# A change to a kernel

A Trainium2 kernel in Tile for eight cores. Each change is traced through the code before it is run; then its result is given, and at the end why.

## The inputs

From the reference program:

~~~python
D_MODEL = 1024
BATCH = 1
SEQ = 256
DEPTH = 2
HEAD_DIM = 64
A_HEADS = D_MODEL // 256
A_VDIM = 2 * HEAD_DIM
A_QK_WIDTH = A_HEADS * 2 * HEAD_DIM
A_V_WIDTH = A_HEADS * A_VDIM
B_HEADS = D_MODEL // 128
B_WIDTH = B_HEADS * HEAD_DIM
IN_WIDTH = 2 * A_QK_WIDTH + A_V_WIDTH + 3 * B_WIDTH
MIX_WIDTH = A_V_WIDTH + B_WIDTH
D_FF = 2816
GRID_W = 64
NA_ROWS = 8
NA_COLS = 16
POOL_WINDOWS = (2, 4, 8, 16)
POOL_GROUPS = 4
POOL_GROUP_DIM = D_MODEL // POOL_GROUPS
ROPE_THETA = 10000.0
Q_BLOCK = 128
EPS = 1e-6
N_MOD = 9
N_EVEN = (DEPTH + 1) // 2
N_ODD = DEPTH // 2
NEG_INF = -1e30
kernel_name = "hybrid_diffattn_natten_pool_macaron_adaln"
_drawn_inputs = setup_float32
def setup_float32(seed: int = 0) -> dict:
    key = jax.random.key(0)
    ks = jax.random.split(key, 17)
    def nrm(k, shape, s):
        return jax.random.normal(k, shape, jnp.float32) * s
    return {
        "x": nrm(ks[0], (BATCH, SEQ, D_MODEL), 1.0),
        "c": nrm(ks[1], (BATCH, D_MODEL), 1.0),
        "ada_w": nrm(ks[2], (DEPTH, D_MODEL, N_MOD * D_MODEL), 0.02),
        "ada_b": nrm(ks[3], (DEPTH, N_MOD * D_MODEL), 0.02),
        "norm_g": 1.0 + nrm(ks[4], (DEPTH, 3, D_MODEL), 0.02),
        "ff_w13": nrm(ks[5], (DEPTH, 2, D_MODEL, 2 * D_FF), D_MODEL ** -0.5),
        "ff_w2": nrm(ks[6], (DEPTH, 2, D_FF, D_MODEL), D_FF ** -0.5),
        "w_in": nrm(ks[7], (N_EVEN, D_MODEL, IN_WIDTH), D_MODEL ** -0.5),
        "w_out": nrm(ks[8], (N_EVEN, MIX_WIDTH, D_MODEL), MIX_WIDTH ** -0.5),
        "a_qk_norm": 1.0 + nrm(ks[9], (N_EVEN, 2, HEAD_DIM), 0.02),
        "a_lambda": nrm(ks[10], (N_EVEN, 4, HEAD_DIM), 0.1),
        "a_subln": 1.0 + nrm(ks[11], (N_EVEN, A_VDIM), 0.02),
        "b_qk_norm": 1.0 + nrm(ks[12], (N_EVEN, 2, HEAD_DIM), 0.02),
        "b_rpb": nrm(ks[13], (N_EVEN, B_HEADS, 2 * NA_ROWS - 1, 2 * NA_COLS - 1), 0.1),
        "pool_w": nrm(ks[14], (N_ODD, POOL_GROUPS, POOL_GROUP_DIM, POOL_GROUP_DIM), POOL_GROUP_DIM ** -0.5),
        "pool_b": nrm(ks[15], (N_ODD, D_MODEL), 0.02),
        "pool_scale": 1.0 + nrm(ks[16], (N_ODD, D_MODEL), 0.1),
    }
def setup_float32(seed=0):
    import zlib
    import numpy as np
    out = dict(_drawn_inputs(seed))
    spreads = {}
    factors = {'norm_g': 5.25,
     'a_qk_norm': 8.0,
     'a_lambda': 4.857,
     'a_subln': 35.273,
     'b_qk_norm': 8.0,
     'b_rpb': 25.105,
     'pool_b': 54.131,
     'pool_scale': 3.188}
    for name, (base, spread) in spreads.items():
        noise = np.random.default_rng([zlib.crc32(name.encode()), seed]).standard_normal(out[name].shape)
        drawn = base * np.exp(spread * noise) if base else spread * noise
        out[name] = __import__('jax').numpy.asarray(drawn.astype(out[name].dtype))
    for name, factor in factors.items():
        out[name] = (out[name] * factor).astype(out[name].dtype)
    return out
def setup_inputs():
    return {k: jnp.asarray(v).astype(jnp.bfloat16) for k, v in setup_float32(0).items()}
~~~

## The kernel

This version passes the check below. Parts that the changes do not touch are left out, as marked.

~~~python
import math
import ml_dtypes
import numpy as np
import concourse.bass as bass
from concourse import mybir
BF = mybir.dt.bfloat16
HF = mybir.dt.float16
F32 = mybir.dt.float32
I32 = mybir.dt.int32
ACTF = mybir.ActivationFunctionType
ALU = mybir.AluOpType
AX = mybir.AxisListType
GROUPS = [list(range(8))]
D = 1024
FF = 2816
FS = 352
EPS = 1e-6
LAMBDA_INIT = 0.8 - 0.6 * math.exp(-0.3 * 0)
ALL8 = ("core_a", "core_b", "hbm")
RQ_MAGIC = float(0x5f300000)
RC, RB, RA = 0.446156423405954, -3.11184801402922, 4.3533157433952905
def input_shard_spec():
    return {
        "c": (None, ALL8),
        "ada_w": (None, ALL8, None),
        "ff_w2": (None, None, ALL8, None),
        "b_rpb": (None, ALL8, None, None),
    }
def _tables():
# ... lines 30 to 40 left out
    cs = np.clip(col - 8, 0, 48)
# ... lines 42 to 61 left out
    for g, w in enumerate((2, 4, 8, 16)):
        P = np.zeros((256, 256), np.float32)
# ... lines 64 to 73 left out
def kernel(tc, ins, outs):
    with tc.sbuf_pool(name="const", bufs=1) as cp, tc.sbuf_pool(name="work", bufs=2) as wp, \
            tc.psum_pool(name="psum", bufs=1) as pp, \
            tc.tile_pool(name="dscr", bufs=1, space=bass.MemoryType.DRAM) as dp:
        with tc.manual_schedule():
            _body(tc, ins, outs, cp, wp, pp, dp)
def _body(tc, ins, outs, cp, wp, pp, dp):
    nc = tc.nc
    V, S, G, T = nc.vector, nc.scalar, nc.gpsimd, nc.tensor
    def ct(name, shape, dt=BF, tag=None):
        return cp.tile(list(shape), dt, name=name, tag=tag or name)
    PB = {"ff": 3, "w2": 2, "sm": 2, "wm": 1}
    def ps(tag, shape=(128, 512), dt=F32):
        return pp.tile(list(shape), dt, name="ps_" + tag, tag=tag, bufs=PB[tag])
    pid = nc.sync.partition_id()
    ha = pid // 2
    recv = {n: [ct(f"rv_{n}{j}", [128, 1024], HF) for j in range(2)] for n in ("f00", "mix", "f01", "f10", "f11")}
# ... lines 91 to 99 left out
    ident = ct("ident", [128, 128])
# ... lines 101 to 106 left out
    ada = [cp.tile([128, 9216], BF, name=f"ada{l}", tag=f"big{l}") for l in range(2)]
# ... lines 108 to 112 left out
    w13 = [cp.tile([128, 8, 2, FS], BF, name=f"w13_{i}", tag=f"w13_{i}") for i in range(2)]
    w2 = [cp.tile([128, 3, 1024], BF, name=f"w2_{i}", tag=f"w2_{i}") for i in range(2)]
    win = ct("win", [128, 8, 576])
    wo_a = ct("wo_a", [128, 1024])
    wo_b = ct("wo_b", [64, 1024])
# ... lines 118 to 120 left out
    pace, depth = [], [7]
    def ld(out, in_):
        d = nc.sync.dma_start(out=out, in_=in_)
        if len(pace) >= depth[0]:
            after(d, pace[-depth[0]])
        pace.append(d)
        return d
    def after(d, dep):
        tc.add_manual_dep(d.ins, dep.ins.name, mybir.DependencyInfo(mybir.DependencyClass.Sync, mybir.DependencyReason.DATA), reason="pace the loads")
    def reuse(i):
        if i == 2:
            w13.append(cp.tile([128, 8, 2, FS], BF, name="w13_2", tag="w13_0"))
            w2.append(cp.tile([128, 3, 1024], BF, name="w2_2", tag="w2_0"))
        else:
            t = cp.tile([128, 9216], BF, name="w_3", tag="big0")
            w13.append(t[:, 0:5632].rearrange("p (k a n) -> p k a n", k=8, a=2))
            w2.append(t[:, 5632:8704].rearrange("p (k n) -> p k n", k=3))
    def load_w13(i, dep=None):
        l, s = divmod(i, 2)
        src = ins["ff_w13"][l, s].rearrange("(k p) n -> p k n", p=128)
        for k in range(0, 8, 2):
            for ab in range(2):
                d = ld(out=w13[i][:, k:k + 2, ab, :], in_=src[:, k:k + 2, bass.ds(pid * FS + ab * FF, FS)])
                if dep is not None:
                    after(d, dep)
                    dep = None
    def load_w2(i, dep=None):
        l, s = divmod(i, 2)
        src = ins["ff_w2"][l, s]
        for f in range(3):
            m = min(128, FS - f * 128)
            d = ld(out=w2[i][0:m, f, :], in_=src[f * 128:f * 128 + m, :])
            if dep is not None:
                after(d, dep)
                dep = None
    def load_ada(l, a, b):
        for s in range(a, b, 768):
            e = min(b, s + 768)
            ld(out=ada[l][:, s:e], in_=ins["ada_w"][l, :, s:e])
    V.memset(rp[:], 0.0)
    scr = dp.tile([7, 64, 128], BF, name="rscr")
    def bias_chain(step):
        if step == 0:
            ld(out=rp[:, 48:79], in_=ins["b_rpb"][0, 0, 4:11, :])
        elif step == 1:
            ld(out=scr[:], in_=rp[:].unsqueeze(1).broadcast_to([7, 64, 128]))
        else:
            sap = scr[:]
            for n in range(2):
                for h in range(2):
                    off = sap.offset + (3 - 2 * n - h) * 8192 + 63
                    ld(out=bias[h * 64:(h + 1) * 64, n, :, :], in_=bass.AP(sap.tensor, off, [[127, 64], [8192, 4], [1, 64]]))
# ... lines 173 to 175 left out
    ld(out=ident[:], in_=d_id[:, :])
    load_ada(0, 0, 2048)
    ld(out=adab[0][:], in_=ins["ada_b"][0, :].rearrange("(a b) -> a b", b=128))
    ld(out=rows[0:48, :], in_=ins["norm_g"][:, :, :].rearrange("l n (k c) -> (l n k) c", c=128))
    bias_chain(0)
    load_w13(0)
    ld(out=xo[:], in_=x[bass.ds(pid * 32, 32), :])
    load_w2(0)
    bias_chain(1)
    load_ada(0, 2048, 5120)
    bias_chain(2)
    ld(out=cB[:], in_=d_cb[:, :])
    ld(out=rt[:], in_=d_rt[bass.ds(pid, 1), :, :].rearrange("o p f -> (o p) f"))
    depth[0] = 5
    wsrc = ins["w_in"][0].rearrange("(k p) n -> p k n", p=128)
    wcols = ((128, 128, ha * 128 + 512), (0, 128, ha * 128), (256, 64, pid * 64 + 1536), (320, 64, pid * 64 + 2048), (384, 128, ha * 128 + 1024), (512, 64, pid * 64 + 2560))
    def load_win(cols, dep=None):
        for o, n, c in cols:
            for k in range(0, 8, 4):
                d = ld(out=win[:, k:k + 4, o:o + n], in_=wsrc[:, k:k + 4, bass.ds(c, n)])
                if dep is not None:
                    after(d, dep)
                    dep = None
    def load_v(dep):
        load_win(wcols[4:], dep)
    load_win(wcols[:4])
    ones = ct("ones", [128, 128], HF)
    V.memset(ones[:], 1.0)
    wrm = ct("wrm", [128, 512], HF)
    V.memset(wrm[:], 0.0)
    sqh = [ct(f"sqh{j}", [128, 6, 65], F32) for j in range(2)]
    for j in range(2):
        V.memset(sqh[j][:, :, 64:65], 64 * EPS / 256)
    sel = cB[:, 0:16]
    epsc = cB[:, 16:32]
    maskB = cB[:, 32:96]
    PERM0 = 96
    def warm(n):
        p = ps("wm")
        for _ in range(n):
            T.matmul(p[:], wrm[:, 0:128], wrm[:], start=True, stop=True)
    def rsqrt(src, n, tag, sb=False):
        np_ = src.shape[0]
        def w(nm):
            return wp.tile([128, n], F32, name=f"rq_{tag}_{nm}", tag=f"rq_{tag}_{nm}")[0:np_, :]
        y, t, u = w("y"), w("t"), w("u")
        V.tensor_scalar(y[:].bitcast(I32), src.bitcast(I32), -0.5, RQ_MAGIC, ALU.mult, ALU.add)
        if n == 1 and sb:
            V.scalar_tensor_tensor(t[:], y[:], src, y[:], ALU.mult, ALU.mult)
        else:
            V.tensor_tensor(t[:], y[:], src, ALU.mult)
            V.tensor_tensor(t[:], t[:], y[:], ALU.mult)
        V.scalar_tensor_tensor(u[:], t[:], RB, t[:], ALU.add, ALU.mult)
        V.scalar_tensor_tensor(y[:], u[:], RA, y[:], ALU.add, ALU.mult)
        return y
    def late_loads():
        load_ada(0, 5120, 9216)
        ld(out=wo_a[:], in_=ins["w_out"][0, bass.ds(ha * 128, 128), :])
        ld(out=wo_b[:], in_=ins["w_out"][0, bass.ds(pid * 64 + 512, 64), :])
        depth[0] = 6
        load_w13(1)
        load_w2(1)
        load_ada(1, 0, 9216)
    def later_loads():
        reuse(2)
        load_w13(2)
    def later2(dep):
        load_w2(2, dep)
        for g in range(4):
            ld(out=pw[:, g], in_=ins["pool_w"][0, g].rearrange("(i p) o -> p i o", p=128))
        ld(out=pm[:].rearrange("p j g t -> p (j g t)"), in_=d_pm[bass.ds(pid, 1), :, :].rearrange("o p f -> (o p) f"))
    def later3(dep):
        reuse(3)
        load_w13(3, dep)
        load_w2(3)
    with tc.collective(replica_groups=GROUPS, shared_outs=shared, sems=38) as cc:
        sems = list(cc.sems)
        def xgather(dst, src, pat):
            sem = sems.pop(0)
            inc = cc.remote_dma_broadcast_einops(dst, src, remote_sem=sem, repeat=pat)
            cc.wait_inc(sem, inc, acquire=[dst])
        def xscatter(dst, src):
            sem = sems.pop(0)
            inc = cc.remote_dma_broadcast_einops(dst[:], src, remote_sem=sem, rearrange="R (S t) c -> S (R t) c")
            cc.wait_inc(sem, inc, acquire=[dst[:]])
        cond = ct("cond", [128, 1], HF)
        S.activation(cond[:], cvec[:], ACTF.Silu)
        mod = [ct(f"mod{l}", [128, 72], F32) for l in range(2)]
        identh = ct("identh", [128, 128], HF)
        id8 = ct("id8", [128, 128], HF)
        mpt = {}
        def mods_mm(name, l, c0, c1, cp_=V.tensor_copy):
            n = c1 - c0
            p = ps("sm")
            T.matmul(p[:, 0:n], adab[l][:, :], id8[0:72, c0:c1], start=True, stop=False, skip_group_check=True)
            for i in range(n):
                m = c0 + i
                T.matmul(p[:, i:i + 1], ada[l][:, m * 128:(m + 1) * 128], cond[:], start=False, stop=True, skip_group_check=True)
            part = ct(f"mp_{name}", [128, n], F32)
            cp_(out=part[:], in_=p[:, 0:n])
            xgather(agm[name][:], part[:], "R p f -> S p R f")
        def mods_part(l, c0, c1):
            if c0 == 0:
                mpt[0] = ps("wm")
                T.matmul(mpt[0][:, 0:72], adab[l][:, :], id8[0:72, 0:72], start=True, stop=False, skip_group_check=True)
            for m in range(c0, c1):
                T.matmul(mpt[0][:, m:m + 1], ada[l][:, m * 128:(m + 1) * 128], cond[:], start=False, stop=True, skip_group_check=True)
        def mods_send(name):
            part = ct(f"mp_{name}", [128, 72], F32)
            V.tensor_copy(out=part[:], in_=mpt[0][:, 0:72])
            xgather(agm[name][:], part[:], "R p f -> S p R f")
        def mods_red(name, l, c0, c1):
            V.tensor_reduce(out=mod[l][:, c0:c1], in_=agm[name][:].rearrange("p r n -> p n r"), axis=AX.X, op=ALU.add)
        g32 = ct("g32", [128, 48], F32)
        def gs_of(l, i):
            t = ct(f"gs{l}{i}", [128, 8], F32)
            V.scalar_tensor_tensor(t[:], mod[l][:, (3 * i + 1) * 8:(3 * i + 2) * 8], 1.0, g32[:, (l * 3 + i) * 8:(l * 3 + i + 1) * 8], ALU.add, ALU.mult)
            return t
        def sh_of(l, i):
            return mod[l][:, 3 * i * 8:3 * i * 8 + 8]
        def gate_of(l, i, f=0.5):
            t = ct(f"gt{l}{i}", [128, 8], F32)
            V.tensor_scalar(t[:], mod[l][:, (3 * i + 2) * 8:(3 * i + 3) * 8], f, None, ALU.mult)
            return t
        warm(12)
        h1 = ct("h1", [128, 8, 256], HF)
# ... lines 302 to 310 left out
        V.tensor_copy(out=identh[:], in_=ident[:])
# ... lines 312 to 314 left out
        p = ps("sm")
# ... lines 316 to 321 left out
            p = ps(("w2", "ff")[k % 2], (128, 256), HF)
# ... lines 323 to 337 left out
        xr = [ct(f"xr{j}", [128, 8, 16], F32) for j in range(2)]
        gt, w2p, gB = {}, {}, []
        bbt = {}
        fst = {}
        def f13(i, j, f, rhs, tag=None):
            if f == 0:
                gt[i, j] = wp.tile([128, 3, 128], HF, name="gff")
                if tag and j == 0:
                    bbt[i] = wp.tile([128, 3, 2], F32, name="bb")
            m = min(128, FS - f * 128)
            w = 129 if tag and j == 0 else 128
            p = ps("ff")
            for ab in range(2):
                for k in range(8):
                    T.matmul(p[0:m, ab * 256:ab * 256 + w], w13[i][:, k, ab, f * 128:f * 128 + m], rhs(j, k), start=(k == 0), stop=(k == 7))
            s = wp.tile([128, 128], HF, name="silu", bufs=3)
            pv = p[0:m].rearrange("p (a n) -> p a n", a=2)
            if tag:
                bb = bbt[i]
                if j == 0:
                    V.tensor_copy(out=bb[0:m, f, :], in_=pv[:, :, 128])
                u = wp.tile([128, 2, 128], HF, name="uff", bufs=3)
                yb = agy[tag][j][0:m].rearrange("p r t -> p (r t)").unsqueeze(1).broadcast_to([m, 2, 128])
                lastx[0] = V.tensor_tensor(u[0:m], pv[:, :, 0:128], yb, ALU.mult)
                S.activation(s[0:m, :], u[0:m, 0], ACTF.Silu, bias=bb[0:m, f, 0:1])
                fst[f] = (s, u)
            else:
                S.activation(s[0:m, :], pv[:, 0, 0:128], ACTF.Silu)
                V.tensor_tensor(gt[i, j][0:m, f, :], s[0:m, :], pv[:, 1, 0:128], ALU.mult)
        def f13g(i, j, f):
            m = min(128, FS - f * 128)
            s, u = fst[f]
            V.scalar_tensor_tensor(gt[i, j][0:m, f, :], u[0:m, 1], bbt[i][0:m, f, 1:2], s[0:m, :], ALU.add, ALU.mult)
        def w2mm(i, j, fs):
            if fs[0] == 0:
                w2p[i, j] = [ps("w2"), ps("w2")]
            for f in fs:
                m = min(128, FS - f * 128)
                for h in range(2):
                    wv = w2[i][0:m, f, h * 512:(h + 1) * 512]
                    T.matmul(w2p[i, j][h][:], gt[i, j][0:m, f, :], wv, start=(f == 0), stop=(f == 2))
        def w2ev(i, j, tag):
            part = wp.tile([128, 1024], HF, name="part", bufs=3)
            if i == 3:
                for h in range(2):
                    c = slice(h * 512, (h + 1) * 512)
                    V.tensor_tensor(part[:, c], w2p[i, j][h][:], gB[0][:, c], ALU.mult)
                xscatter(recv[tag][j], part[:])
                return
            V.tensor_copy(out=part[:, 0:512], in_=w2p[i, j][0][:])
            d = S.copy(part[:, 512:1024], w2p[i, j][1][:])
            xscatter(recv[tag][j], part[:])
            return d
        def bck(v):
            return v.unsqueeze(2).broadcast_to([128, 8, 16])
        nst, xgo, lastx = {}, {}, [None]
        def fold(l, i, gate, gs, E=V):
            t = ct(f"ggs{l}{i}", [128, 8], F32)
            E.tensor_tensor(t[:], gate, gs, ALU.mult)
            return t
        def shift_col(tag, sh):
            V.tensor_copy(out=agh[tag][0][:, 1024:1032], in_=sh)
        def prep(j, gs, add=None, E=G):
            xgo[j] = wp.tile([128, 8, 16], F32, name="xgo")
            if add is not None:
                E.tensor_tensor(xr[j][:], xr[j][:], bck(add), ALU.add)
            E.tensor_tensor(xgo[j][:], xr[j][:], bck(gs), ALU.mult)
        def upd_mm(j, tag):
            p = ps("sm")
            for k in range(8):
                T.matmul(p[:, k * 16:(k + 1) * 16], recv[tag][j][:, k * 128:(k + 1) * 128], sel, start=True, stop=True)
            return p[:, 0:128].rearrange("p (k t) -> p k t", k=8)
        def upd(j, p, gate, ggs, tag):
            t = wp.tile([128, 8, 16], F32, name="utg")
            V.tensor_tensor(t[:], p, bck(ggs), ALU.mult)
            tmp = wp.tile([128, 8, 16], F32, name="utmp")
            V.tensor_tensor(tmp[:], p, bck(gate), ALU.mult)
            xg = wp.tile([128, 16, 8], HF, name="nh", bufs=3)
            lastx[0] = V.tensor_tensor(xg[:].rearrange("p t k -> p k t"), t[:], xgo[j][:], ALU.add)
            if tag:
                xgather(agh[tag][j][:, 0:1024].rearrange("p (r f) -> p r f", r=8), xg[:].rearrange("p t k -> p (t k)"), "R p f -> S p R f")
            V.tensor_tensor(xr[j][:], xr[j][:], tmp[:], ALU.add)
            nrm_sq(j)
            return xg
        def nrm_sq(j):
            sq = wp.tile([128, 8, 16], BF, name="nsq")
            S.activation(sq[:], xr[j][:], ACTF.Square)
            nst[j] = sq
        def upd_h(j, gate, gs):
            p = upd_mm(j, "f00")
            tmp = wp.tile([128, 8, 16], F32, name="utmp")
            V.tensor_tensor(tmp[:], p, bck(gate), ALU.mult)
            V.tensor_tensor(xr[j][:], xr[j][:], tmp[:], ALU.add)
            nrm_sq(j)
            xgo[j] = wp.tile([128, 8, 16], F32, name="xgo")
            V.tensor_tensor(xgo[j][:], xr[j][:], bck(gs), ALU.mult)
        def nrm_h(j, sh):
            y = nrm_y(j)
            V.tensor_tensor(xgo[j][:], xgo[j][:], y[:].unsqueeze(1).broadcast_to([128, 8, 16]), ALU.mult)
            h = wp.tile([128, 16, 8], HF, name="nh", bufs=3)
            lastx[0] = V.tensor_tensor(h[:].rearrange("p t k -> p k t"), xgo[j][:], bck(sh), ALU.add)
            xgather(agh["mix"][j][:, 0:1024].rearrange("p (r f) -> p r f", r=8), h[:].rearrange("p t k -> p (t k)"), "R p f -> S p R f")
        def nrm_y(j):
            sq = nst[j]
            p = ps("sm")
            T.matmul(p[:, 0:16], ones[:], epsc, start=True, stop=False)
            for k in range(8):
                T.matmul(p[:, 0:16], ones[:], sq[:, k, :], start=False, stop=(k == 7))
            return rsqrt(p[:, 0:16], 16, "n")
        def nrm_bc(j, tag):
            xgather(agy[tag][j][:], nrm_y(j)[:], "R p f -> S p R f")
        def nrm_tok(j):
            sq = nst[j]
            p = ps("sm")
            T.matmul(p[0:16, 0:1], epsc, ones[:, 0:1], start=True, stop=False)
            for k in range(8):
                T.matmul(p[0:16, 0:1], sq[:, k, :], ones[:, 0:1], start=False, stop=(k == 7))
            return rsqrt(p[0:16, 0:1], 1, "t", True)
        def rhs_of(tag):
            return lambda j, k: agh[tag][j][:, k:(1032 if j == 0 else 1024):8]
        def nat(t, j):
            return t.rearrange("p (s jj t) -> p s jj t", s=8, jj=2)[:, :, j, :]
# ... lines 460 to 462 left out
        p = ps("sm", (128, 8, 32), BF)
# ... lines 464 to 471 left out
        p = ps("wm")
        T.matmul(p[:, 0:18], rows[0:66, :], ident[0:66, 48:66], start=True, stop=True)
        prm = ct("prm", [128, 18], F32)
        V.tensor_copy(out=prm[:], in_=p[:, 0:18])
# ... lines 476 to 481 left out
        V.tensor_reduce(out=lams[:], in_=lamp[:], axis=AX.X, op=ALU.add)
# ... lines 483 to 487 left out
        def two(v):
            return v.unsqueeze(1).broadcast_to([128, 2, 64])
        for j in range(2):
            G.tensor_tensor(cg[j][:, 2:4, :], two(rt[:, j * 128:j * 128 + 64]), two(gsc[:, 1, :]), ALU.mult)
# ... lines 492 to 503 left out
        w2ev(0, 1, "f00")
        S.activation(lame[:], lams[:], ACTF.Exp)
        evl = G.tensor_tensor(cg[1][:, 0:2, :], two(rt[:, 256:320]), two(gsc[:, 0, :]), ALU.mult)
        depth[0] = 5
        load_v(evl)
        depth[0] = 3
        late_loads()
        depth[0] = 3
        later_loads()
        G.tensor_tensor(sg[1][:, 0:2, :], two(rt[:, 320:384]), two(gsc[:, 0, :]), ALU.mult)
        nlam = ct("nlam", [128, 1], F32)
        V.scalar_tensor_tensor(nlam[:], lame[:, 1:2], -LAMBDA_INIT, lame[:, 0:1], ALU.add, ALU.subtract)
        biasm = ct("biasm", [128, 2, 256])
        V.tensor_tensor(biasm[:].rearrange("p n (r c) -> p (n r) c", c=64), bias[:].rearrange("p n r c -> p (n r) c"), maskB.unsqueeze(1).broadcast_to([128, 8, 64]), ALU.add)
        warm(6)
        hk = lambda j, k: agh["mix"][j][:, k:1024:8]
        def proj_x(j):
            px = ps("ff")
            for k in range(8):
                T.matmul(px[:, 0:384], hk(j, k), win[:, k, 0:384], start=(k == 0), stop=(k == 7))
            return px
        def proj_y(j):
            py = ps("w2")
            for k in range(8):
                T.matmul(py[:, 0:192], hk(j, k), win[:, k, 384:576], start=(k == 0), stop=(k == 7))
            return py
        p_u1 = lambda: upd_h(1, gate10[:], gs20[:])
        wo_s = ct("wo_s", [128, 1024], HF, "xt0")
        va = [ct(f"va{j}", [128, 128], HF) for j in range(2)]
# ... lines 533 to 540 left out
        def qknorm_a(j, px):
            a = 2 if j == 0 else 0
            if j == 1:
                V.scalar_tensor_tensor(px[:, 0:128], px[:, 0:128], msk[:, 1:2], qs0[:], ALU.mult, ALU.add)
            xv = px[:, 0:384].rearrange("p (n d) -> p n d", d=64)
            S.activation(sqh[j][:, a:6, 0:64], xv[:, a:6, :], ACTF.Square, scale=1.0 / 16)
            if j == 0:
                S.activation(qs0[:], px[:, 0:128], ACTF.Copy, scale=msk[:, 0:1])
            ss = ct(f"ssh{j}", [128, 6], F32)
            t1 = wp.tile([128, 6, 64], F32, name="qt1")
            V.tensor_tensor(t1[:, a:6, :], xv[:, a:6, :], cg[j][:, a:6, :], ALU.mult)
            t2 = wp.tile([128, 4, 64], F32, name="qt2", bufs=1)
            V.tensor_tensor(t2[:, a:4, :], xv[:, a:4, :], sg[j][:, a:4, :], ALU.mult)
            qst[j] = (ss, t1)
            G.tensor_tensor(t1[:, a:4, 0:32], t1[:, a:4, 0:32], t2[:, a:4, 32:64], ALU.add)
            G.tensor_tensor(t1[:, a:4, 32:64], t1[:, a:4, 32:64], t2[:, a:4, 0:32], ALU.add)
        def qknorm_b(j):
            a = 2 if j == 0 else 0
            n = 6 - a
            ss, t1 = qst[j]
            V.tensor_reduce(out=ss[:, a:6], in_=sqh[j][:, a:6, :], axis=AX.X, op=ALU.add)
            yh = rsqrt(ss[:, a:6], n, f"h{j}")
            xnh = wp.tile([128, 6, 64], HF, name="qkn")
            V.tensor_tensor(xnh[:, a:6, :], t1[:, a:6, :], yh[:].unsqueeze(2).broadcast_to([128, n, 64]), ALU.mult)
            xnt[j] = xnh
        def qktr(j):
            xnh = xnt[j]
            pt = ps("sm", (128, 512), HF)
            c = slice(j * 128, (j + 1) * 128)
            if j == 1:
                T.transpose(pt[:, 384:512], xnh[:, 0:2, :].rearrange("p n d -> p (n d)"), identh[:])
            T.transpose(pt[:, 0:128], xnh[:, 2:4, :].rearrange("p n d -> p (n d)"), identh[:])
            T.transpose(pt[0:64, 128:256], xnh[:, 4, :], identh[:])
            T.transpose(pt[0:64, 256:384], xnh[:, 5, :], identh[:])
            if j == 1:
                S.copy(qT[:], pt[:, 384:512])
            V.tensor_copy(out=kT[:, c], in_=pt[:, 0:128])
            S.copy(qbT[:, c], pt[0:64, 128:256])
            V.tensor_copy(out=kbT[:, c], in_=pt[0:64, 256:384])
        px0 = proj_x(0)
        qknorm_a(0, px0)
        p_u1()
        sb_p = ps("ff")
        first = True
        for n in range(2):
            for n2 in range(2):
                o0 = PERM0 + (n2 * 2 + n) * 128
                T.matmul(sb_p[:, n * 256:(n + 1) * 256], cB[:, o0:o0 + 128], biasm[:, n2, :].rearrange("p (s j t) -> p j s t", s=8, j=2), start=first, stop=False, skip_group_check=True)
                first = False
        nrm_h(1, sh20)
        qknorm_b(0)
        mods_mm("B2", 0, 40, 72, S.copy)
        px1 = proj_x(1)
        qknorm_a(1, px1)
        qktr(0)
        py0 = proj_y(0)
        py1 = proj_y(1)
        qknorm_b(1)
        mods_red("B2", 0, 40, 72)
        gate20 = gate_of(0, 1, 1.0)
        gs30, sh30 = gs_of(0, 2), sh_of(0, 2)
        ggs30 = fold(0, 2, gate20[:], gs30[:], G)
        shift_col("f01", sh30)
        for j in range(2):
            prep(j, gs30[:])
        for j, py in enumerate((py0, py1)):
            S.copy(va[j][:], py[:, 0:128])
            S.copy(vb[j][:], py[:, 128:192])
        S.activation(wo_s[:], wo_a[:], ACTF.Copy, scale=gsub[:])
        qktr(1)
        sa_p = [ps("wm"), ps("w2")]
        for m in range(2):
            T.matmul(sa_p[m][:, 0:256], qT[m * 64:(m + 1) * 64, :], kT[m * 64:(m + 1) * 64, :], start=True, stop=True)
        for n in range(2):
            T.matmul(sb_p[:, n * 256:(n + 1) * 256], qbT[:, n * 128:(n + 1) * 128], kbT[:], start=False, stop=True, skip_group_check=True)
        nm = ct("nm", [128, 4], F32)
        lsum = ct("lsum", [128, 4], F32)
        rl = ct("rl", [128, 4], F32)
        P = ct("P", [128, 4, 256], HF, "xt1")
        for m in range(2):
            V.tensor_reduce(out=nm[:, m:m + 1], in_=sa_p[m][:, 0:256], axis=AX.X, op=ALU.max, negate=True)
        V.tensor_reduce(out=nm[:, 2:4], in_=sb_p[:].rearrange("p (n k) -> p n k", n=2), axis=AX.X, op=ALU.max, negate=True)
        for i in range(4):
            s = sa_p[i][:, 0:256] if i < 2 else sb_p[:, (i % 2) * 256:(i % 2) * 256 + 256]
            S.activation(P[:, i, :], s, ACTF.Exp, bias=nm[:, i:i + 1], accum_out=lsum[:, i:i + 1])
        pta = ps("sm", (128, 2, 2, 128), HF)
        wta = ct("wta", [128, 2, 2, 128], HF, "xn0")
        for m in range(2):
            for j in range(2):
                T.transpose(pta[:, m, j, :], P[:, m, j * 128:(j + 1) * 128], identh[:])
            V.tensor_copy(out=wta[:, m], in_=pta[:, m])
        V.reciprocal(rl[:, 0:2], lsum[:, 0:2])
        V.tensor_scalar(rl[:, 1:2], rl[:, 1:2], nlam[:], None, ALU.mult)
        o_p = ps("ff")
        for m in range(2):
            for j in range(2):
                T.matmul(o_p[:, m * 128:(m + 1) * 128], wta[:, m, j, :], va[j][:], start=(j == 0), stop=(j == 1))
        t0 = ct("t0", [128, 128], F32)
        S.activation(t0[:], o_p[:, 0:128], ACTF.Copy, scale=rl[:, 0:1])
        V.reciprocal(rl[:, 2:4], lsum[:, 2:4])
        for n in range(2):
            V.tensor_scalar(P[:, 2 + n, :], P[:, 2 + n, :], rl[:, 2 + n:3 + n], None, ALU.mult)
        ptb = ps("sm", (128, 2, 256), HF)
        for n in range(2):
            for j in range(2):
                T.transpose(ptb[:, j, n * 128:(n + 1) * 128], P[:, 2 + n, j * 128:(j + 1) * 128], identh[:])
        ot = ct("ot", [128, 128], F32)
        V.scalar_tensor_tensor(ot[:], o_p[:, 128:256], rl[:, 1:2], t0[:], ALU.mult, ALU.add)
        oss = ct("oss", [128, 1], F32)
        ojk = ct("ojk", [128, 128], F32)
        S.activation(ojk[:], ot[:], ACTF.Square, accum_out=oss[:])
        wtb = ct("wtb", [128, 2, 256], HF, "xn1")
        V.tensor_copy(out=wtb[:], in_=ptb[:])
        ob_p = ps("ff")
        for j in range(2):
            T.matmul(ob_p[0:64, 0:256], vb[j][:], wtb[:, j, :], start=(j == 0), stop=(j == 1))
        xxo = ct("xxo", [128, 1], F32)
        V.tensor_scalar(xxo[:], oss[:], 128 * EPS, None, ALU.add)
        ob = ct("ob", [64, 256], HF)
        S.copy(ob[:], ob_p[0:64, 0:256])
        yo = rsqrt(xxo[:], 1, "o", True)
        rsm = ct("rsm", [128, 2], F32)
        V.tensor_scalar(rsm[:], msk, yo[:], None, ALU.mult)
        pto = ps("sm", (128, 2, 128), HF)
        oT = ct("oT", [128, 2, 128], HF)
        otm = ct("otm", [128, 2, 128], HF)
        warm(2)
        for j in range(2):
            V.tensor_scalar(otm[:, j], ot[:], rsm[:, j:j + 1], None, ALU.mult)
            T.transpose(pto[:, j], otm[:, j], identh[:])
        pm_ = [[ps("w2"), ps("w2")], [ps("ff"), ps("ff")]]
        for j in range(2):
            for h in range(2):
                T.matmul(pm_[j][h][:], ob[:, j * 128:(j + 1) * 128], wo_b[:, h * 512:(h + 1) * 512], start=True, stop=False)
        for j in range(2):
            if j == 0:
                V.tensor_copy(out=oT[:, j], in_=pto[:, j])
            else:
                S.copy(oT[:, j], pto[:, j])
        for j in range(2):
            part = wp.tile([128, 1024], HF, name="part", bufs=3)
            for h in range(2):
                T.matmul(pm_[j][h][:], oT[:, j], wo_s[:, h * 512:(h + 1) * 512], start=False, stop=True)
            V.tensor_copy(out=part[:, 0:512], in_=pm_[j][0][:])
            S.copy(part[:, 512:1024], pm_[j][1][:])
            xscatter(recv["mix"][j], part[:])
        S.activation(lams[:], lams[:], ACTF.Silu)
        for j in range(2):
            upd(j, upd_mm(j, "mix"), gate20[:], ggs30[:], "f01")
            mods_part(1, j * 36, j * 36 + 36)
            nrm_bc(j, "f01")
        mods_send("C")
        def stage(i, tag, pre, consts, post0, post1, last=False, mid=None, mid2=None):
            rh = rhs_of(tag)
            f13(i, 0, 0, rh, tag)
            if mid:
                mid(lastx[0])
            f13(i, 0, 1, rh, tag)
            f13g(i, 0, 0)
            for fn in pre[:1]:
                fn()
            f13(i, 0, 2, rh, tag)
            f13g(i, 0, 1)
            for fn in pre[1:]:
                fn()
            f13g(i, 0, 2)
            w2mm(i, 0, (0, 1, 2))
            w2ev(i, 0, tag)
            f13(i, 1, 0, rh, tag)
            c = consts()
            f13(i, 1, 1, rh, tag)
            f13g(i, 1, 0)
            if not last:
                post0(0, c)
            f13(i, 1, 2, rh, tag)
            f13g(i, 1, 1)
            if not last:
                post1(0, c)
            f13g(i, 1, 2)
            w2mm(i, 1, (0, 1, 2))
            w2ev(i, 1, tag)
            if mid2:
                mid2()
            if last:
                post0(0, c)
            return [lambda: post0(1, c), lambda: post1(1, c)]
        gdg = []
        def gate_rows_a():
            for h in range(2):
                dg = wp.tile([128, 4, 128], HF, name="gdg")
                for k in range(4):
                    G.tensor_scalar(dg[:, k, :], ident[:], cs["g3"][:, h * 4 + k:h * 4 + k + 1], None, ALU.mult)
                gdg.append(dg)
        def gate_rows_b():
            gB.append(ct("gB", [128, 1024], F32, "h1"))
            for h in range(2):
                p = ps("wm")
                for k in range(4):
                    T.matmul(p[:, k * 128:(k + 1) * 128], ones[:], gdg[h][:, k, :], start=True, stop=True)
                S.copy(gB[0][:, h * 512:(h + 1) * 512], p[:])
        cs = {}
        def consts1():
            mods_red("C", 1, 0, 72)
            gate, gs = gate_of(0, 2), gs_of(1, 0)
            ggs = fold(1, 0, gate[:], gs[:])
            shift_col("f10", sh_of(1, 0))
            for j in range(2):
                prep(j, gs[:])
            cs["g3"] = gate_of(1, 2)
            gate_rows_a()
            return gate, ggs
        def post_a(tag_in, tag_out):
            def f(j, c):
                upd(j, upd_mm(j, tag_in), c[0][:], c[1][:], tag_out)
            return f
        pre = stage(1, "f01", [], consts1, post_a("f01", "f10"), lambda j, c: nrm_bc(j, "f10"), mid=later2, mid2=gate_rows_b)
        def consts2():
            gate, gs = gate_of(1, 0), gs_of(1, 1)
            ggs = fold(1, 1, gate[:], gs[:])
            for j in range(2):
                prep(j, gs[:])
            return gate, ggs
        xgs = [None, None]
        def pool_consts():
            for nm in ("psc", "pbs"):
                cs[nm] = ct(nm, [128, 8], F32)
            G.tensor_tensor(cs["psc"][:], mod[1][:, 40:48], posc, ALU.mult)
            G.tensor_tensor(cs["pbs"][:], cs["psc"][:], pob, ALU.mult)
            cs["gs"] = gs_of(1, 2)
            cs["ggs"] = fold(1, 2, cs["psc"][:], cs["gs"][:])
            shift_col("f11", sh_of(1, 2))
        def pool_a(j, c):
            xgs[j] = upd(j, upd_mm(j, "f10"), c[0][:], c[1][:], None)
        def pool_b(j, c):
            pu = ps("wm", (16, 1024), HF)
            for k in range(8):
                T.transpose(pu[:, k * 128:(k + 1) * 128], xgs[j][:, :, k], identh[:])
            u = wp.tile([16, 1024], HF, name="pu", tag="part", bufs=3)
            S.copy(u[:, 0:512], pu[:, 0:512])
            V.tensor_copy(out=u[:, 512:1024], in_=pu[:, 512:1024])
            xgather(agu[j][:], u[:], "R t c -> S (R t) c")
            y = nrm_tok(j)
            xgather(agt[j][:], y[:], "R t c -> S (R t) c")
            prep(j, cs["gs"][:], cs["pbs"][:])
        def consts2b():
            c = consts2()
            pool_consts()
            return c
        pre = stage(2, "f10", pre, consts2b, pool_a, pool_b, mid=later3)
        pre[0]()
        pre[1]()
        hp = ps("sm")
        pms = ct("pms", [128, 2, 4, 32], HF)
        for j in range(2):
            V.tensor_scalar(pms[:, j], pm[:, j], agt[j][:], None, ALU.mult)
        for k in range(8):
            for j in range(2):
                T.matmul(hp[:, k * 32:(k + 1) * 32], agu[j][:, k * 128:(k + 1) * 128], pms[:, j, k // 2, :], start=(j == 0), stop=(j == 1))
        hps = ct("hps", [128, 8, 32], HF)
        V.tensor_copy(out=hps[:, 0:4], in_=hp[:, 0:128].rearrange("p (k t) -> p k t", k=4))
        S.copy(hps[:, 4:8], hp[:, 128:256].rearrange("p (k t) -> p k t", k=4))
        yp = ps("sm")
        for k in range(8):
            g = k // 2
            for i in range(2):
                T.matmul(yp[:, k * 32:(k + 1) * 32], pw[:, g, i, (k % 2) * 128:(k % 2) * 128 + 128], hps[:, g * 2 + i, :], start=(i == 0), stop=(i == 1))
        xtok = []
        ypv = [yp[:, 0:256].rearrange("p (k j t) -> p k j t", k=8, j=2)[:, :, j, :] for j in range(2)]
        upd(0, ypv[0], cs["psc"][:], cs["ggs"][:], "f11")
        upd(1, ypv[1], cs["psc"][:], cs["ggs"][:], "f11")
        nrm_bc(0, "f11")
        def tok_major():
            for j in range(2):
                x16 = wp.tile([128, 8, 16], HF, name="x16")
                G.tensor_copy(out=x16[:], in_=xr[j][:])
                p = ps("wm", (16, 1024), HF)
                for k in range(8):
                    T.transpose(p[:, k * 128:(k + 1) * 128], x16[:, k, :], identh[:])
                xtok.append(ct(f"xtok{j}", [16, 1024], HF, ("xn0", "xn1")[j]))
                S.copy(xtok[j][:], p[:])
        od = outs[0][0].rearrange("(s jj t) c -> jj s t c", jj=2, t=16)
        def fin(j, c):
            xo16 = wp.tile([16, 1024], BF, name="xo16", tag="part", bufs=3)
            for h in range(2):
                p = ps("ff")
                c = slice(h * 512, (h + 1) * 512)
                T.matmul(p[0:16, :], identh[0:16, 0:16], xtok[j][:, c], start=True, stop=False)
                T.matmul(p[0:16, :], sel, recv["f11"][j][:, c], start=False, stop=True)
                if h == 0:
                    V.tensor_copy(out=xo16[:, c], in_=p[0:16, :])
                else:
                    S.copy(xo16[:, c], p[0:16, :])
            xgather(ago[j][:], xo16[:], "R t c -> S (R t) c")
            nc.sync.dma_start(out=od[j], in_=ago[j][:])
        stage(3, "f11", [lambda: nrm_bc(1, "f11")], tok_major, fin, None, True)[0]()
~~~

## The check

Each version is built for the chip and then run in the instruction-level simulator with its race detector on. The run must end, and the outputs must be finite and agree with the reference within bounds. A version can fail by a data race, a semaphore race, a deadlock, NaN or inf, wrong values, a read of memory that it has not written, or a refusal by the build. The simulator fills memory that was never written with NaN and refuses most reads of bytes that still belong to an earlier tile. Tile gives a tile its slot at its first write; tiles of one tag take their slots in the order in which the code first writes them, while other ready work may be reordered; a deadlock over slots is found when the kernel is built.

## Change 1, to the kernel above

~~~diff
--- before.py
+++ after.py
@@ -210,8 +210,8 @@
     epsc = cB[:, 16:32]
     maskB = cB[:, 32:96]
     PERM0 = 96
-    def warm(n):
-        p = ps("wm")
+    def warm(n, tag="wm"):
+        p = ps(tag)
         for _ in range(n):
             T.matmul(p[:], wrm[:, 0:128], wrm[:], start=True, stop=True)
     def rsqrt(src, n, tag, sb=False):
@@ -230,24 +230,27 @@
         return y
     def late_loads():
         load_ada(0, 5120, 9216)
-        ld(out=wo_a[:], in_=ins["w_out"][0, bass.ds(ha * 128, 128), :])
+    def late_loads2(dep):
+        depth[0] = 7
+        d = ld(out=wo_a[:], in_=ins["w_out"][0, bass.ds(ha * 128, 128), :])
+        after(d, dep)
         ld(out=wo_b[:], in_=ins["w_out"][0, bass.ds(pid * 64 + 512, 64), :])
-        depth[0] = 6
         load_w13(1)
         load_w2(1)
         load_ada(1, 0, 9216)
     def later_loads():
         reuse(2)
+        depth[0] = 3
         load_w13(2)
     def later2(dep):
+        reuse(3)
         load_w2(2, dep)
+        load_w2(3)
         for g in range(4):
             ld(out=pw[:, g], in_=ins["pool_w"][0, g].rearrange("(i p) o -> p i o", p=128))
         ld(out=pm[:].rearrange("p j g t -> p (j g t)"), in_=d_pm[bass.ds(pid, 1), :, :].rearrange("o p f -> (o p) f"))
     def later3(dep):
-        reuse(3)
         load_w13(3, dep)
-        load_w2(3)
     with tc.collective(replica_groups=GROUPS, shared_outs=shared, sems=38) as cc:
         sems = list(cc.sems)
         def xgather(dst, src, pat):
@@ -374,16 +377,10 @@
             for f in fs:
                 m = min(128, FS - f * 128)
                 for h in range(2):
-                    wv = w2[i][0:m, f, h * 512:(h + 1) * 512]
+                    wv = (w2g if i == 3 else w2[i])[0:m, f, h * 512:(h + 1) * 512]
                     T.matmul(w2p[i, j][h][:], gt[i, j][0:m, f, :], wv, start=(f == 0), stop=(f == 2))
         def w2ev(i, j, tag):
             part = wp.tile([128, 1024], HF, name="part", bufs=3)
-            if i == 3:
-                for h in range(2):
-                    c = slice(h * 512, (h + 1) * 512)
-                    V.tensor_tensor(part[:, c], w2p[i, j][h][:], gB[0][:, c], ALU.mult)
-                xscatter(recv[tag][j], part[:])
-                return
             V.tensor_copy(out=part[:, 0:512], in_=w2p[i, j][0][:])
             d = S.copy(part[:, 512:1024], w2p[i, j][1][:])
             xscatter(recv[tag][j], part[:])
@@ -508,8 +505,6 @@
         load_v(evl)
         depth[0] = 3
         late_loads()
-        depth[0] = 3
-        later_loads()
         G.tensor_tensor(sg[1][:, 0:2, :], two(rt[:, 320:384]), two(gsc[:, 0, :]), ALU.mult)
         nlam = ct("nlam", [128, 1], F32)
         V.scalar_tensor_tensor(nlam[:], lame[:, 1:2], -LAMBDA_INIT, lame[:, 0:1], ALU.add, ALU.subtract)
@@ -588,9 +583,12 @@
                 T.matmul(sb_p[:, n * 256:(n + 1) * 256], cB[:, o0:o0 + 128], biasm[:, n2, :].rearrange("p (s j t) -> p j s t", s=8, j=2), start=first, stop=False, skip_group_check=True)
                 first = False
         nrm_h(1, sh20)
+        warm(6)
+        late_loads2(lastx[0])
+        later_loads()
         qknorm_b(0)
+        px1 = proj_x(1)
         mods_mm("B2", 0, 40, 72, S.copy)
-        px1 = proj_x(1)
         qknorm_a(1, px1)
         qktr(0)
         py0 = proj_y(0)
@@ -608,11 +606,12 @@
             S.copy(vb[j][:], py[:, 128:192])
         S.activation(wo_s[:], wo_a[:], ACTF.Copy, scale=gsub[:])
         qktr(1)
-        sa_p = [ps("wm"), ps("w2")]
+        sa_p = [ps("w2"), ps("w2")]
         for m in range(2):
             T.matmul(sa_p[m][:, 0:256], qT[m * 64:(m + 1) * 64, :], kT[m * 64:(m + 1) * 64, :], start=True, stop=True)
         for n in range(2):
             T.matmul(sb_p[:, n * 256:(n + 1) * 256], qbT[:, n * 128:(n + 1) * 128], kbT[:], start=False, stop=True, skip_group_check=True)
+        warm(2)
         nm = ct("nm", [128, 4], F32)
         lsum = ct("lsum", [128, 4], F32)
         rl = ct("rl", [128, 4], F32)
@@ -635,6 +634,7 @@
         for m in range(2):
             for j in range(2):
                 T.matmul(o_p[:, m * 128:(m + 1) * 128], wta[:, m, j, :], va[j][:], start=(j == 0), stop=(j == 1))
+        warm(1)
         t0 = ct("t0", [128, 128], F32)
         S.activation(t0[:], o_p[:, 0:128], ACTF.Copy, scale=rl[:, 0:1])
         V.reciprocal(rl[:, 2:4], lsum[:, 2:4])
@@ -644,6 +644,7 @@
         for n in range(2):
             for j in range(2):
                 T.transpose(ptb[:, j, n * 128:(n + 1) * 128], P[:, 2 + n, j * 128:(j + 1) * 128], identh[:])
+        warm(1)
         ot = ct("ot", [128, 128], F32)
         V.scalar_tensor_tensor(ot[:], o_p[:, 128:256], rl[:, 1:2], t0[:], ALU.mult, ALU.add)
         oss = ct("oss", [128, 1], F32)
@@ -654,6 +655,7 @@
         ob_p = ps("ff")
         for j in range(2):
             T.matmul(ob_p[0:64, 0:256], vb[j][:], wtb[:, j, :], start=(j == 0), stop=(j == 1))
+        warm(1)
         xxo = ct("xxo", [128, 1], F32)
         V.tensor_scalar(xxo[:], oss[:], 128 * EPS, None, ALU.add)
         ob = ct("ob", [64, 256], HF)
@@ -664,14 +666,13 @@
         pto = ps("sm", (128, 2, 128), HF)
         oT = ct("oT", [128, 2, 128], HF)
         otm = ct("otm", [128, 2, 128], HF)
-        warm(2)
+        pm_ = [[ps("w2"), ps("w2")], [ps("ff"), ps("ff")]]
+        for j in range(2):
+            for h in range(2):
+                T.matmul(pm_[j][h][:], ob[:, j * 128:(j + 1) * 128], wo_b[:, h * 512:(h + 1) * 512], start=True, stop=False)
         for j in range(2):
             V.tensor_scalar(otm[:, j], ot[:], rsm[:, j:j + 1], None, ALU.mult)
             T.transpose(pto[:, j], otm[:, j], identh[:])
-        pm_ = [[ps("w2"), ps("w2")], [ps("ff"), ps("ff")]]
-        for j in range(2):
-            for h in range(2):
-                T.matmul(pm_[j][h][:], ob[:, j * 128:(j + 1) * 128], wo_b[:, h * 512:(h + 1) * 512], start=True, stop=False)
         for j in range(2):
             if j == 0:
                 V.tensor_copy(out=oT[:, j], in_=pto[:, j])
@@ -685,81 +686,81 @@
             S.copy(part[:, 512:1024], pm_[j][1][:])
             xscatter(recv["mix"][j], part[:])
         S.activation(lams[:], lams[:], ACTF.Silu)
+        warm(6)
         for j in range(2):
             upd(j, upd_mm(j, "mix"), gate20[:], ggs30[:], "f01")
-            mods_part(1, j * 36, j * 36 + 36)
-            nrm_bc(j, "f01")
+        mods_part(1, 0, 36)
+        nrm_bc(0, "f01")
+        mods_part(1, 36, 72)
         mods_send("C")
+        nrm_bc(1, "f01")
         def stage(i, tag, pre, consts, post0, post1, last=False, mid=None, mid2=None):
             rh = rhs_of(tag)
             f13(i, 0, 0, rh, tag)
             if mid:
                 mid(lastx[0])
+            if len(pre) == 1:
+                pre[0]()
             f13(i, 0, 1, rh, tag)
             f13g(i, 0, 0)
-            for fn in pre[:1]:
-                fn()
+            if len(pre) == 2:
+                pre[0]()
             f13(i, 0, 2, rh, tag)
             f13g(i, 0, 1)
-            for fn in pre[1:]:
-                fn()
             f13g(i, 0, 2)
+            if len(pre) == 2:
+                pre[1]()
             w2mm(i, 0, (0, 1, 2))
+            c = consts()
             w2ev(i, 0, tag)
+            if c:
+                c[2]()
             f13(i, 1, 0, rh, tag)
-            c = consts()
             f13(i, 1, 1, rh, tag)
             f13g(i, 1, 0)
             if not last:
                 post0(0, c)
             f13(i, 1, 2, rh, tag)
             f13g(i, 1, 1)
-            if not last:
-                post1(0, c)
             f13g(i, 1, 2)
+            post1(0, c)
             w2mm(i, 1, (0, 1, 2))
             w2ev(i, 1, tag)
             if mid2:
                 mid2()
-            if last:
-                post0(0, c)
             return [lambda: post0(1, c), lambda: post1(1, c)]
-        gdg = []
+        gdg = ct("gdg", [128, 8, 128], HF, "h1")
         def gate_rows_a():
+            for k in range(8):
+                S.activation(gdg[:, k, :], ident[:], ACTF.Copy, scale=cs["g3"][:, k:k + 1])
+        gps = []
+        def gate_rows_b():
             for h in range(2):
-                dg = wp.tile([128, 4, 128], HF, name="gdg")
+                gps.append(ps("ff"))
                 for k in range(4):
-                    G.tensor_scalar(dg[:, k, :], ident[:], cs["g3"][:, h * 4 + k:h * 4 + k + 1], None, ALU.mult)
-                gdg.append(dg)
-        def gate_rows_b():
-            gB.append(ct("gB", [128, 1024], F32, "h1"))
-            for h in range(2):
-                p = ps("wm")
-                for k in range(4):
-                    T.matmul(p[:, k * 128:(k + 1) * 128], ones[:], gdg[h][:, k, :], start=True, stop=True)
-                S.copy(gB[0][:, h * 512:(h + 1) * 512], p[:])
+                    T.matmul(gps[h][:, k * 128:(k + 1) * 128], ones[:], gdg[:, h * 4 + k, :], start=True, stop=True)
+        w2g = cp.tile([128, 3, 1024], HF, name="w2g", tag="w2_1")
+        def fold_w2(f, h):
+            m = min(128, FS - f * 128)
+            c = slice(h * 512, (h + 1) * 512)
+            V.tensor_tensor(w2g[0:m, f, c], w2[3][0:m, f, c], gps[h][0:m, :], ALU.mult)
         cs = {}
         def consts1():
             mods_red("C", 1, 0, 72)
             gate, gs = gate_of(0, 2), gs_of(1, 0)
             ggs = fold(1, 0, gate[:], gs[:])
             shift_col("f10", sh_of(1, 0))
-            for j in range(2):
-                prep(j, gs[:])
             cs["g3"] = gate_of(1, 2)
-            gate_rows_a()
-            return gate, ggs
+            return gate, ggs, lambda: [prep(j, gs[:]) for j in range(2)]
         def post_a(tag_in, tag_out):
             def f(j, c):
                 upd(j, upd_mm(j, tag_in), c[0][:], c[1][:], tag_out)
             return f
-        pre = stage(1, "f01", [], consts1, post_a("f01", "f10"), lambda j, c: nrm_bc(j, "f10"), mid=later2, mid2=gate_rows_b)
+        pre = stage(1, "f01", [], consts1, post_a("f01", "f10"), lambda j, c: nrm_bc(j, "f10"), mid=later2, mid2=gate_rows_a)
         def consts2():
             gate, gs = gate_of(1, 0), gs_of(1, 1)
             ggs = fold(1, 1, gate[:], gs[:])
-            for j in range(2):
-                prep(j, gs[:])
-            return gate, ggs
+            return gate, ggs, lambda: [prep(j, gs[:]) for j in range(2)]
         xgs = [None, None]
         def pool_consts():
             for nm in ("psc", "pbs"):
@@ -787,7 +788,13 @@
             pool_consts()
             return c
         pre = stage(2, "f10", pre, consts2b, pool_a, pool_b, mid=later3)
+        gate_rows_b()
+        fold_w2(0, 0)
+        fold_w2(0, 1)
+        fold_w2(1, 0)
+        warm(5)
         pre[0]()
+        fold_w2(1, 1)
         pre[1]()
         hp = ps("sm")
         pms = ct("pms", [128, 2, 4, 32], HF)
@@ -804,32 +811,30 @@
             g = k // 2
             for i in range(2):
                 T.matmul(yp[:, k * 32:(k + 1) * 32], pw[:, g, i, (k % 2) * 128:(k % 2) * 128 + 128], hps[:, g * 2 + i, :], start=(i == 0), stop=(i == 1))
-        xtok = []
         ypv = [yp[:, 0:256].rearrange("p (k j t) -> p k j t", k=8, j=2)[:, :, j, :] for j in range(2)]
         upd(0, ypv[0], cs["psc"][:], cs["ggs"][:], "f11")
         upd(1, ypv[1], cs["psc"][:], cs["ggs"][:], "f11")
         nrm_bc(0, "f11")
-        def tok_major():
-            for j in range(2):
-                x16 = wp.tile([128, 8, 16], HF, name="x16")
-                G.tensor_copy(out=x16[:], in_=xr[j][:])
-                p = ps("wm", (16, 1024), HF)
-                for k in range(8):
-                    T.transpose(p[:, k * 128:(k + 1) * 128], x16[:, k, :], identh[:])
-                xtok.append(ct(f"xtok{j}", [16, 1024], HF, ("xn0", "xn1")[j]))
-                S.copy(xtok[j][:], p[:])
+        warm(5)
+        nrm_bc(1, "f11")
+        fold_w2(2, 0)
+        fold_w2(2, 1)
+        x16 = [wp.tile([128, 8, 16], HF, name="x16") for _ in range(2)]
+        for j in range(2):
+            G.tensor_copy(out=x16[j][:], in_=xr[j][:])
         od = outs[0][0].rearrange("(s jj t) c -> jj s t c", jj=2, t=16)
         def fin(j, c):
             xo16 = wp.tile([16, 1024], BF, name="xo16", tag="part", bufs=3)
             for h in range(2):
-                p = ps("ff")
+                p = ps(("sm", "ff")[j])
                 c = slice(h * 512, (h + 1) * 512)
-                T.matmul(p[0:16, :], identh[0:16, 0:16], xtok[j][:, c], start=True, stop=False)
-                T.matmul(p[0:16, :], sel, recv["f11"][j][:, c], start=False, stop=True)
+                for k in range(4):
+                    T.matmul(p[0:16, k * 128:(k + 1) * 128], x16[j][:, h * 4 + k, :], identh[:], start=(k == 0), stop=False, skip_group_check=True)
+                T.matmul(p[0:16, :], sel, recv["f11"][j][:, c], start=False, stop=True, skip_group_check=True)
                 if h == 0:
                     V.tensor_copy(out=xo16[:, c], in_=p[0:16, :])
                 else:
                     S.copy(xo16[:, c], p[0:16, :])
             xgather(ago[j][:], xo16[:], "R t c -> S (R t) c")
             nc.sync.dma_start(out=od[j], in_=ago[j][:])
-        stage(3, "f11", [lambda: nrm_bc(1, "f11")], tok_major, fin, None, True)[0]()
+        stage(3, "f11", [], lambda: None, None, fin, True)[1]()
~~~

### Trace

1. Hunks in order.
 - `warm` gains a tag, and every call still uses the default `wm`.
 - Loads: `late_loads` keeps only `load_ada(0, 5120, 9216)`. `late_loads2(dep)` takes wo_a, wo_b, w13[1], w2[1] and ada[1]. `reuse(3)` and `load_w2(3)` move from `later3` to `later2` (tag big0).
 - `w2mm` reads `w2g` when i == 3, and the gB branch of `w2ev` is removed.
 - The load calls move after `nrm_h(1, sh20)`, `proj_x(1)` goes before `mods_mm("B2")`, and `sa_p` takes two `w2` banks.
 - Several `warm` calls are added, and the `pm_` matmuls go before the `pto` transposes.
 - `mods_part` and `nrm_bc(1, "f01")` are reordered, and `stage` is reordered.
 - `gdg` is an SBUF tile on tag h1, `gps` is two `ff` banks, and `w2g` is on tag w2_1.
 - `prep` moves into a third tuple member. `fin` transposes in PSUM and is now post1, with j=0 in `sm` and j=1 in `ff`.

2. Does a load now come too late, or wait in a circle? `load_ada(0, 5120, 9216)` is still traced before `mods_mm("B2", 0, 40, 72)`, which reads columns 5120 to 9215. wo_a is written in `late_loads2`, before `S.activation(wo_s[:], wo_a[:], ...)`. Its dependency is `lastx[0]` set by `nrm_h(1)`, and that V op needs recv f00[1] and the statistics, none of them loaded later on sync. `load_w2(2, dep)` waits for the multiply of `f13(1, 0, 0)`, which needs w13[1], queued earlier. `load_w13(3, dep)` waits for `f13(2, 0, 0)`, which needs w13[2], also queued earlier. Pacing always points back at `pace[-depth[0]]`. No circle appears.

3. Are the reused SBUF slots free, and in which order are they written? big0: `w_3` is first written by `load_w2(3)` in stage 1. The last read of ada[0] is the B2 group, earlier. The later `load_w13(3)` writes columns 0:5632 and `load_w2(3)` writes 5632:8704, which are disjoint. The list order holds, as `reuse(2)` runs before `reuse(3)`. w2_0: w2[2] follows w2[0], whose readers ended in stage 0. w2_1: `w2g` is 3×1024×2 = 6144 bytes, like w2[1], and is first written after stage 2. w2[1] is last read by `w2mm(1, 1, ...)`. h1: `gdg` needs 2048 bytes where h1 has 4096, and it is first written by `gate_rows_a` at the end of stage 1. gB is no longer allocated or read.

4. Is the name `w2g` bound when `w2mm` runs in stage 0? The expression `(w2g if i == 3 else w2[i])` touches the name only for i == 3. Stage 3 comes after the assignment.

5. Is `w2g` filled completely before its read? The calls are (0,0), (0,1), (1,0), then (1,1) after `pre[0]()`, then (2,0) and (2,1). That makes six halves, all before `stage(3, ...)`. For f=2, m = 96 rows are written and `w2mm` reads `[0:m]` with the same m. The operands are bf16 SBUF and fp32 PSUM, so there is one PSUM input; the Trainium skill's PSUM page allows a Vector instruction at most one. w2[3] comes from `load_w2(3)` over the same rows.

6. Is the algebra the same? `gps[h]` = ones.T @ (ident scaled per partition by g3). Each row therefore holds g3 for the 512 channels h*512 to h*512+511. Multiplying column n of w2 by g3[n] equals scaling the output column afterwards. The reference factor 0.5 sits in `gate_of(1, 2)`. `cs["g3"]` is written in `consts1`, and `gate_rows_a` runs at `mid2`, later. w2g in fp16 has weights around 0.02 times a gate below about 1, far from overflow. The old branch multiplied in fp32 once; the new rounding is of fp16 size.

7. PSUM slots. The `ff` tag has three. Around attention the sequence is px0, sb_p, px1, o_p, ob_p, pm, pm. The last two need sb_p (read by its reduce and the Exps) and o_p (read by t0 and ot), all earlier. `sa_p` takes the slots of py0 and py1, whose S.copy readers are traced before. Their Exp readers precede `pm_[0]`. The `wm` warms: `warm(6)` precedes mpt, and no warm falls between `mods_part(1, 0, 36)` and `mods_send("C")`, where `nrm_bc(0)` uses `sm`. `gps` holds two `ff` slots from `gate_rows_b` to `fold_w2(2, 1)`. Meanwhile `upd_mm`, `nrm_tok`, hp and yp use `sm`, while the pool transposes and warms use `wm`. No slot cycle.

8. The mpt group: does splitting it lose accumulation? The `start=True` matmul is issued when c0 == 0, covering 0:72, and all columns then add with `start=False`. Its bank receives nothing else before the copy.

9. `stage` by hand. i=1: pre is empty, both length tests fail, and `f13g(0, 2)` follows `f13g(0, 1)`. The fst entries for f=0,1,2 fit silu and uff with three slots. `consts1` waits for gather C, sent before the stage on every core. `c[2]()` then runs prep, ahead of `post0(0, c)`, which reads `xgo[0]`. i=2: pre has two entries. `pre[0]` runs upd on j=1 with the stage 1 `xgo[1]`, and `pre[1]` sends f10 statistics before j=1 needs agy f10[1]. `c[2]()` comes after both, so xr[1] is current when xgo is rebuilt. `pool_b(0)` rebuilds `xgo[0]` after `pool_a(0)` has read it. i=3: `consts` returns None, `if c:` skips, and `last` skips post0. `post1(0, c)` is `fin(0)`, and the returned `[1]` is `fin(1)`.

10. Does `fin(0)` run before its data exists? It reads recv f11[0], sent by `w2ev(3, 0)`, earlier in the stage, with `cc.wait_inc(..., acquire=[dst[:]])`. `fin(1)` follows `w2ev(3, 1)`. The `part` tag cycles part, xo16, part, xo16 over three slots; the fourth needs only the first, whose send does not depend on it.

11. The new accumulation in `fin`: k=0 has `start=True`, k=1..3 `start=False`, then a 512-column matmul adds. By the Trainium skill's PSUM page, `first_mm` clears the bits of the whole bank on the written quadrants, so k=1..3 find clear bits in their own columns and overwrite. After them all 512 columns have the bit set, and the sel matmul adds. Shapes: lhsT x16 [128,16], rhs identh [128,128], out [16,128] = x16 transposed, matching channels h*512 + k*128. All of it fits one 2 KiB bank.

12. Is x16 the final residual? `G.tensor_copy(out=x16[j][:], in_=xr[j][:])` is traced after both `upd(..., "f11")` calls, and those calls write xr last. Two x16 tiles fit two buffers.

13. Semaphores: the f01 gathers change order identically on all cores, each popping its own semaphore. The f11 statistics are still sent once per j, and C once. The count popped is therefore unchanged against 38. Whether agy, agm and the other gather buffers share tags lies in lines left out; the printed code addresses them by separate names.

14. `gate_rows_a` on ScalarE: Copy with a [128,1] scale from SBUF, fp16 to SBUF, is legal. ident stays live, and eight slices fill all of `gdg` before `gate_rows_b`.

15. Weighing: no fault was found. The riskiest new access is `w2g` in the w2_1 slot with weights from w2[3]. It closes on `load_w2(3)` in `later2` and on the six `fold_w2` calls ahead of stage 3. Next comes the bit-driven sum in `fin`, closed by `start=(k == 0)`. The forecast is a pass, with remaining doubt over the unseen buffer declarations.

Verdict before the run: it passes the check (chance of passing: 87 in 100).

### Result

The version passed the check.

## Why change 1 passed

A near version deadlocked:

~~~text
concourse.bass_interp.DeadlockException: Deadlock detected!
Tile ps_wm_1003 (needed by I-1004, InstMatmult from kernel.py::216) is waiting for a slot of tag 'wm' of pool 'psum' (bufs=1); all of that tag's slots are held by ps_wm_957.
If the tiles on a line above must be live at the same time, raise bufs= for their tag or give some of them another tag.
Core 0, ins I-1005, InstMatmult from kernel.py::216 deadlocked waiting for instruction I-1004, InstMatmult from kernel.py::216 to start in instruction I-1005
Core 0, ins I-1006, InstMatmult from kernel.py::216 deadlocked waiting for instruction I-1005, InstMatmult from kernel.py::216 to start in instruction I-1006
[cut]
~~~

From that version to this one (the hunks that bear on the fault; 6 others are left out):

~~~diff
--- before.py
+++ after.py
@@ -606,9 +607,10 @@
         S.activation(wo_s[:], wo_a[:], ACTF.Copy, scale=gsub[:])
         qktr(1)
-        sa_p = [ps("wm"), ps("w2")]
+        sa_p = [ps("w2"), ps("w2")]
         for m in range(2):
             T.matmul(sa_p[m][:, 0:256], qT[m * 64:(m + 1) * 64, :], kT[m * 64:(m + 1) * 64, :], start=True, stop=True)
         for n in range(2):
             T.matmul(sb_p[:, n * 256:(n + 1) * 256], qbT[:, n * 128:(n + 1) * 128], kbT[:], start=False, stop=True, skip_group_check=True)
+        warm(2)
         nm = ct("nm", [128, 4], F32)
         lsum = ct("lsum", [128, 4], F32)
@@ -682,14 +687,12 @@
             xscatter(recv["mix"][j], part[:])
         S.activation(lams[:], lams[:], ACTF.Silu)
-        mods_part(1, 0, 44)
-        warm(3)
-        upd(0, upd_mm(0, "mix"), gate20[:], ggs30[:], "f01")
-        mods_part(1, 44, 58)
+        warm(6)
+        for j in range(2):
+            upd(j, upd_mm(j, "mix"), gate20[:], ggs30[:], "f01")
+        mods_part(1, 0, 36)
         nrm_bc(0, "f01")
-        mods_part(1, 58, 72)
-        upd(1, upd_mm(1, "mix"), gate20[:], ggs30[:], "f01")
+        mods_part(1, 36, 72)
         mods_send("C")
-        warm(4)
-        pre_mix = [lambda: nrm_bc(1, "f01")]
+        nrm_bc(1, "f01")
         def stage(i, tag, pre, consts, post0, post1, last=False, mid=None, mid2=None):
             rh = rhs_of(tag)
~~~

The place where this change could most easily have broken is the single `wm` bank. `PB` gives that tag one buffer. `mpt[0] = ps("wm")` is taken when `c0 == 0` and must stay live until `V.tensor_copy(out=part[:, 0:72], in_=mpt[0][:, 0:72])` in `mods_send`. Any other `ps("wm")` first written after that tile's first matmul and before the last `mods_part` matmul waits for a slot whose release depends on instructions later in the same TensorE order.

In this version all six `warm(6)` matmuls stand before `mods_part(1, 0, 36)`. Between it and `mods_send("C")` come only `nrm_bc(0, "f01")`, which uses `sm`, and `mods_part(1, 36, 72)`, which writes the same tile.

The near version calls `mods_part(1, 0, 44)` and then `warm(3)`, with `mods_part(1, 44, 58)` and `mods_part(1, 58, 72)` still to come. The message fits: `ps_wm_1003`, needed by I-1004, a matmul of the `warm` loop, waits for tag `wm`, bufs=1, held by `ps_wm_957`. The numbers identify the held tile as `mpt[0]`: tile 1003 comes directly before its first matmul I-1004, so tiles and instructions share one count, and the 45 matmuls of `mods_part(1, 0, 44)` (one for the bias, 44 for the columns) fill exactly 958 to 1002 after tile 957. I-1005 and I-1006, the other two of the three matmuls, wait behind I-1004.

No other added warm stands between the matmuls of a live `wm` tile. `sa_p` now takes two `w2` banks; kept in `wm`, its first tile would make `warm(2)` wait for the reduce and the Exp that read it, but these need no later TensorE instruction, so by the code that is a stall and not the same cycle (not run).

On a chip. No chip run of this version is shown, and a pass in the simulator leaves that open.

The trace in hindsight. The forecast was right. Step 7 decided it: "no warm falls between `mods_part(1, 0, 36)` and `mods_send("C")`" is the protecting fact. It noted the new `sa_p` banks without saying that they keep `wm` free for `warm(2)`. Step 10 is right in "cycles part, xo16, part, xo16": in stage 3 `fin(0)` precedes `w2mm(3, 1)` and `fin(1)` is last. In step 14 "fp16 to SBUF" describes the output: `ident` is BF, the output HF. Step 13 and the closing doubt rested on left-out declarations; the pass settles them for the simulator.

To carry over. When warm-up matmuls are added on a PSUM tag with one buffer, list every tile of that tag and check that none first written before the new tile is still to be written after the new tile's first write in TensorE order, or has a read left that needs a later TensorE instruction.
